# A change to a kernel

A Trainium2 kernel in raw Bass. Each change is traced through the code before it is run; then its result is given, and at the end why.

## The inputs

From the reference program:

~~~python
D_MODEL = 1024
BATCH = 1
SEQ = 1024
DEPTH = 1
N_MIXERS = 2
MLSTM_HEADS = 4
MLSTM_DK = 128
MLSTM_DV = D_MODEL // MLSTM_HEADS
MLSTM_CHUNK = 128
QK_WIDTH = MLSTM_HEADS * MLSTM_DK
V_WIDTH = MLSTM_HEADS * MLSTM_DV
N_GATE_COLS = 4 * MLSTM_HEADS
MLSTM_IN_WIDTH = 2 * QK_WIDTH + 2 * V_WIDTH + N_GATE_COLS
FORGET_BIAS = 3.0
POOL_WINDOWS = (2, 4, 8, 16)
POOL_GROUPS = len(POOL_WINDOWS)
POOL_GROUP_WIDTH = D_MODEL // POOL_GROUPS
D_FF = 4 * D_MODEL
PLE_DIM = 256
N_MLSTM_LAYERS = (DEPTH + N_MIXERS - 1) // N_MIXERS
N_POOL_LAYERS = DEPTH // N_MIXERS
EPS = 1e-6
RWKV_HEADS = 8
RWKV_HEAD_DIM = 64
RWKV_WIDTH = RWKV_HEADS * RWKV_HEAD_DIM
DECAY_LORA = 64
ICLR_LORA = 64
GN_EPS = 64e-5
ATT_HEADS = 8
ATT_HEAD_DIM = 64
ATT_WIDTH = ATT_HEADS * ATT_HEAD_DIM
KV_LATENT = 128
IDX_HEADS = 8
IDX_HEAD_DIM = 64
TOPK_MAX = 256
Q_BLOCK = 128
NUM_BUCKETS = 32
MAX_DISTANCE = 128
NORM_EPS = 1e-6
N_SHIFT = 3 * RWKV_WIDTH + DECAY_LORA + ICLR_LORA
N_IN = sum(COL_SIZES)
def setup_inputs(seed=0):
    out = dict(first_inputs(seed))
    for name, value in second_inputs(seed + 1).items():
        if name != "x":
            out[name + "_2"] = value
    return out
def setup_inputs(seed=0):
    import zlib
    import numpy as np
    out = dict(_drawn_inputs(seed))
    spreads = {}
    factors = {'norm_ple': 8.0,
     'ple_gate_b': 8.0,
     'ada_b_2': 5.023,
     'norm_g_2': 4.541,
     'w2_2': 5.173,
     'a0_2': 2.76,
     'k_k_2': 74.681,
     'k_a_2': 3.061,
     'lnx_g_2': 58.431,
     'lnx_b_2': 200.0,
     'kv_norm_g_2': 8.0,
     'w_uk_2': 4.048,
     'rel_bias_2': 23.42}
    for name, (base, spread) in spreads.items():
        noise = np.random.default_rng([zlib.crc32(name.encode()), seed]).standard_normal(out[name].shape)
        drawn = base * np.exp(spread * noise) if base else spread * noise
        out[name] = __import__('jax').numpy.asarray(drawn.astype(out[name].dtype))
    for name, factor in factors.items():
        out[name] = (out[name] * factor).astype(out[name].dtype)
    return out
~~~

## The kernel

This version passes the check below. Parts that the changes do not touch are left out, as marked.

~~~python
import numpy as np
import concourse.bass as bass
from concourse import mybir
from concourse.alu_op_type import AluOpType as ALU
F32 = mybir.dt.float32
F32R = mybir.dt.float32r
ACT = mybir.ActivationFunctionType
AX = mybir.AxisListType.X
P = 128
T = 1024
D = 1024
HALF = 512
KT = D // P
# ... lines 14 to 34 left out
PARAMS = [("norm_mix", 8), ("norm_mlp", 8), ("norm_ple", 8), ("norm_final", 8), ("head_norm", 8),
          ("ple_gate_b", 8), ("c", 8), ("ada_b", 24), ("norm_g", 8), ("mu", 13), ("w0", 4), ("a0", 4),
          ("k_k", 4), ("k_a", 4), ("r_k", 4), ("lnx_g", 4), ("lnx_b", 4), ("kv_norm", 1),
          ("final_g", 8), ("b_gates", 1)]
# ... lines 39 to 42 left out
CONSTS = [("ident", 128), ("ones", 128), ("head_ones", 128), ("causal", 128), ("mask_fwd", 128),
# ... lines 44 to 55 left out
def constant_tile():
# ... lines 57 to 61 left out
    put("ident", (i == j).astype(np.float32))
    put("ones", np.ones((P, P), np.float32))
    put("head_ones", (i // RL == j // RL).astype(np.float32))
    put("causal", np.where(j <= i, 0.0, FAR).astype(np.float32))
# ... lines 66 to 108 left out
def half(hf):
    return slice(hf * HALF, (hf + 1) * HALF)
class Stream:
    def __init__(self, nc, m, name):
        S = new_semaphore(nc)
# ... lines 114 to 120 left out
    def loads(self, sp, weights, units, others=None):
# ... lines 122 to 135 left out
    def hi(self, act, n, s):
        act.wait_ge(self.loaded[s], (n - s) * 8 + 16)
        act.wait_ge(self.products, n * 2)
        self.nc.scalar.copy(self.m.w_hi[:, s, :], self.m.w_raw[:, s, :]).then_inc(self.hi_ready, 1)
    def his(self, act, units):
        act.wait_ge(self.loaded[0], 16)
        self.nc.scalar.copy(self.m.w_hi[:, 0, :], self.m.w_raw[:, 0, :]).then_inc(self.hi_ready, 1)
# ... lines 143 to 158 left out
    def half_products(self, pe, n, s, hf, tiles):
        m, nc = self.m, self.nc
        for k, (bank, xh, xl, first, final) in enumerate(tiles):
# ... lines 162 to 165 left out
            last = nc.tensor.matmul(out, m.w_lo[:, s, w], m.rounded(xh, half(hf)), start=False, stop=final)
# ... lines 167 to 179 left out
    def drain(self, eng, hf, units, take, credit=2, per_unit=None):
# ... lines 181 to 218 left out
class Units:
    def __init__(self, nc, m, name, halves):
        S = new_semaphore(nc)
# ... lines 222 to 230 left out
    def hi(self, act, n):
        act.wait_ge(self.loaded[n % SLOTS], 16 * (n // SLOTS + 1))
        self.nc.scalar.copy(self.m.hi4[:, n % SLOTS, :], self.m.raw4[:, n % SLOTS, :]).then_inc(self.hi_ready, 1)
# ... lines 234 to 243 left out
    def half_product_at(self, pe, n, bank, hi_at, lo_at, ready=None):
# ... lines 245 to 255 left out
    def half_product(self, pe, n, bank, hf, hi, lo, taken, before, ready=None):
# ... lines 257 to 271 left out
def load_scan_rows(sp, m, d, c, q):
    src = m.d["scan_rows"][q, scan_row(d, c):scan_row(d, c) + MH].rearrange("r t -> (r t)")
    sp.dma_start(m.tmp[:, 2 * q + d, :], src.partition_broadcast(P)).then_inc(m.rows_loaded[q][d], 16)
def scan_mask(nc, m, u):
    d = SCAN_UNITS[u][0]
    mask = m.const("mask_bwd" if d else "mask_fwd").unsqueeze(1).to_broadcast([P, MH, L])
    nc.gpsimd.tensor_tensor(m.tmp[:, 4 + d, :].rearrange("p (h t) -> p h t", h=MH), m.tmp[:, d, :].rearrange("p (h t) -> p h t", h=MH),
                            mask, ALU.add).then_inc(m.masked, 1)
def scan_decays(nc, m, act, u):
# ... lines 281 to 283 left out
    for h in range(MH):
        a = m.tmp[:, 4 + d, h * L:(h + 1) * L]
        ins = nc.scalar.activation(a, a, ACT.Exp, bias=m.gcols[:, 0, r + h:r + h + 1], scale=-1.0)
    ins.then_inc(m.decay_ready, 1)
def mlstm_front(nc, m):
    S = new_semaphore(nc)
    earlier = len(IN_USE)
# ... lines 291 to 310 left out
    gates = m.tmp[0:16, 0:2, :]
    rows = [m.tmp[0:64, n, 0:256] for n in range(8)]
# ... lines 313 to 330 left out
    with nc.Block() as block:
# ... lines 332 to 388 left out
        def _(pe):
            def turn_values(n):
                pe.wait_ge(taken, 2 * n + 2)
                for hf in range(2):
                    if n > V1:
                        pe.wait_ge(v_copied, 2 * (n - V1) + hf - 1)
                    for c in range(4):
                        last = nc.tensor.transpose(m.ps[:, 6 + hf, c * P:(c + 1) * P],
                                                   m.chunk(VSLOT + n % 4, slice(hf * HALF + c * P, hf * HALF + (c + 1) * P)), m.const("ident"))
                    last.then_inc(v_turned, 1)
            def turn_keys(c):
# ... lines 400 to 403 left out
                for h in range(MH):
                    last = nc.tensor.transpose(m.ps[:, 6 + c % 2, h * P:(h + 1) * P],
                                               m.chunk(QK + MH + h, slice(c * L, (c + 1) * L)), m.const("ident"))
                last.then_inc(k_turned, 1)
            def squares_summed(k):
                if k == 1:
                    pe.wait_ge(consts_loaded, 16)
                if 1 <= k < 3:
                    pe.wait_ge(all_added, k)
                    nc.tensor.matmul(m.ps[:, 5 + k, :], m.const("ones"), even[:, half(k - 1)], start=True, stop=True
# ... lines 414 to 425 left out
            for n in range(2, FRONT):
# ... lines 427 to 437 left out
                if n == 11:
                    pe.wait_ge(v_copied, 16)
                    pe.wait_ge(exp_ready, 4)
                    for q, r in enumerate((g, w, em)):
                        nc.tensor.transpose(m.ps[:, 6, 64 * q:64 * q + 64], r, m.const("ident")[0:64, 0:64]
                                            ).then_inc(turned, 1)
        @block.scalar
        def _(act):
            def rounded_x(k):
                act.wait_ge(x_loaded[k], 16)
                nc.scalar.mul(m.rounded(XF + k), m.chunk(XR + k), m.par("norm_mix", k)).then_inc(x_hi, 1)
# ... lines 449 to 454 left out
            nc.scalar.copy(m.gcols[:, 0, 0:1], m.chunk(QK, slice(0, 1)))
# ... lines 456 to 468 left out
            for n in range(2, FRONT):
# ... lines 470 to 485 left out
                if V1 <= v < K1:
                    for hf in range(2):
                        act.wait_ge(v_turned, 2 * (v - V1) + hf + 1)
                        h, part = divmod(v - V1, 2)
                        nc.scalar.copy(m.values[:, 4 * hf:4 * hf + 4, h, part * P:(part + 1) * P],
# ... lines 491 to 495 left out
                if n >= Q1:
                    c = 2 * (n - Q1) + 1
                    act.wait_ge(k_turned, c + 1)
                    nc.scalar.copy(m.ktok(c), m.ps[:, 6 + c % 2, :]).then_inc(k_copied[1], 1)
# ... lines 500 to 614 left out
def mlstm_scan(nc, m):
# ... lines 616 to 618 left out
    mxb = [m.tmp[:, d, :] for d in range(2)]
    qi = [m.tmp[:, 2 + d, :] for d in range(2)]
    arg = [m.tmp[:, 4 + d, :] for d in range(2)]
    prob = [m.tmp[:, 6 + d, :] for d in range(2)]
# ... lines 623 to 627 left out
    S = new_semaphore(nc)
    earlier = len(IN_USE)
# ... lines 630 to 650 left out
    with nc.Block() as block:
# ... lines 652 to 670 left out
        def _(pool):
            for u, (d, c, s) in enumerate(units):
# ... lines 673 to 683 left out
        def _(act):
            def take_heads(u):
                d, c, _ = units[u]
                act.wait_ge(den_ready, u + 1)
                for h in range(MH):
                    nc.scalar.mul(head_sum(c, h), num_bank(h), den[:, MH * d + h:MH * d + h + 1]).then_inc(first_taken, 1)
            for u, (d, c, s) in enumerate(units):
# ... lines 691 to 694 left out
                if s < NC - 1:
                    for h in range(MH):
                        r = scan_row(d, c) + h
                        ins = nc.scalar.mul(wv[d][:, h, :], m.values[:, c, h, :], m.gcols[:, 1, r:r + 1])
# ... lines 699 to 706 left out
            for k in range(OG_EARLY):
                nc.scalar.mul(m.rounded(OX + k), m.chunk(ORAW + k), m.par("norm_mix", k)).then_inc(m.o_hi, 1)
        @block.tensor
        def _(pe):
# ... lines 711 to 726 left out
            for u, (d, c, s) in enumerate(units):
# ... lines 728 to 749 left out
        def _(dve):
# ... lines 751 to 790 left out
            for u, (d, c, s) in enumerate(units):
# ... lines 792 to 827 left out
class Mlp:
    def __init__(self, nc, m, x_loaded):
        S = new_semaphore(nc)
# ... lines 831 to 877 left out
    def c12(self, o):
        return self.m.tmp[:, 2 + o, :]
# ... lines 880 to 925 left out
def block_one_tail(nc, m):
    S = new_semaphore(nc)
# ... lines 928 to 966 left out
    R = [m.tmp[:, hf, :] for hf in range(2)]
    sq = [m.tmp[:, 2 + q, :] for q in range(2)]
    sq4 = [m.tmp[:, q, :] for q in (2, 3, 6, 7)]
    S1 = [m.tmp[:, 4 + hf, :] for hf in range(2)]
    S2 = [m.tmp[:, 6 + hf, :] for hf in range(2)]
    acc = [m.tmp[:, 6 + q, :] for q in range(2)]
# ... lines 973 to 978 left out
    ckv_r = [m.tmp[:, 2 + hf, :] for hf in range(2)]
# ... lines 980 to 992 left out
    with nc.Block() as block:
        @block.sync
        def _(sp):
# ... lines 996 to 1004 left out
            def after_attention_unit(i):
# ... lines 1006 to 1017 left out
                elif i == 10:
                    sp.wait_ge(bias_stored, 16)
                    sp.dma_start(m.d["bias_copies"], m.d["bias_rows"].unsqueeze(1).to_broadcast([AH, P, NDIST])
# ... lines 1021 to 1108 left out
        def _(pe):
# ... lines 1110 to 1113 left out
            def token_sums(bank, tile):
                return nc.tensor.matmul(m.ps[:, bank, :], m.const("ones"), tile, start=True, stop=True)
            def turn_heads(f):
                for hf in range(2):
# ... lines 1118 to 1121 left out
                    for c in range(4):
                        last = nc.tensor.transpose(m.ps[:, 4 + q % 4, c * P:(c + 1) * P],
                                                   m.chunk(HS + 4 * hf + c, slice(f * P, (f + 1) * P)), m.const("ident"))
# ... lines 1125 to 1132 left out
            def ada_columns(f):
                pe.wait_ge(ada_added, 8 * f)
                pe.wait_ge(mlp.taken, taken_before(f) + 2 * PAIRS + 1)
                for c in range(2):
                    for t in range(4):
                        ins = nc.tensor.matmul(m.ps[:, PAIRS, 4 * c + t:4 * c + t + 1], acc[c][:, t * P:(t + 1) * P],
                                               m.const("ones")[:, 0:1], start=True, stop=True)
                ins.then_inc(ada_turned, 1)
            def block_sum(tile, t, col):
                return nc.tensor.matmul(m.ps[:, 6, col:col + 1], tile[:, t * P:(t + 1) * P], m.const("ones")[:, 0:1],
                                        start=True, stop=True)
            def block_spread(bank, stat, t, col):
                return nc.tensor.matmul(m.ps[:, bank, t * P:(t + 1) * P], stat[:, col:col + 1].to_broadcast([P, P]),
                                        m.const("ident"), start=True, stop=True)
# ... lines 1147 to 1193 left out
            def mlp_product(s):
# ... lines 1195 to 1198 left out
                for k in range(4):
# ... lines 1200 to 1203 left out
                    nc.tensor.matmul(out, mlp.ring_hi(s)[:, w], mlp.hi(f, i, k), start=first, stop=False, skip_group_check=onto)
                    nc.tensor.matmul(out, mlp.ring_hi(s)[:, w], mlp.lo(f, i, k), start=False, stop=False, skip_group_check=onto)
                    last = nc.tensor.matmul(out, mlp.ring_lo(s)[:, w], mlp.hi(f, i, k), start=False, stop=(k == 3), skip_group_check=onto)
                last.then_inc(mlp.products, 1)
            for s in range(MP):
                f, i, o = where(s)
                if s == 3:
                    pe.wait_ge(h_gated, 2 * KT)
                    for hf in range(2):
                        pe.wait_ge(x_added, 2 * KT - 3 + hf)
                        token_sums(6 + hf, S1[hf]).then_inc(summed, 1)
# ... lines 1215 to 1231 left out
            def gate_sums(k):
# ... lines 1233 to 1237 left out
                for t in (2 * (k % 2), 2 * (k % 2) + 1):
                    ins = block_sum(S1[h], t, 4 * h + t)
# ... lines 1240 to 1249 left out
            def join_sums(hf):
                def issue(k):
# ... lines 1252 to 1254 left out
                    if k < 4:
                        block_sum(S2[hf], k, k)
                        ins = block_sum(S1[hf], k, 4 + k)
# ... lines 1258 to 1287 left out
            def turn(bank, chunk, hf, done):
                for t in range(4):
                    last = nc.tensor.transpose(m.ps[:, bank, t * P:(t + 1) * P],
                                               m.chunk(chunk, slice(hf * HALF + t * P, hf * HALF + (t + 1) * P)), m.const("ident"))
# ... lines 1292 to 1303 left out
            def after_unit(i):
                hf, u = divmod(i, NA)
                if u == 2:
                    pe.wait_ge(ckv_squared, hf + 1)
                    nc.tensor.matmul(m.ps[:, 4, :], m.const("ones"), ckv_r[hf], start=True, stop=True).then_inc(ckv_summed, 1)
# ... lines 1309 to 1330 left out
        def _(act):
            def make_and_square(j):
# ... lines 1333 to 1336 left out
                nc.scalar.mul(m.chunk(*to), x, m.par("norm_mlp", k)).then_inc(mlp.x_made, 1)
                if 2 <= k:
                    act.wait_ge(x_added, 2 * k + hf - 3)
                nc.scalar.activation(sq[hf] if k else S1[hf], x, ACT.Square).then_inc(x_squared, 1)
            def weights_hi(s):
# ... lines 1342 to 1354 left out
                nc.scalar.copy(mlp.ring_hi(s), mlp.weights_raw(s)).then_inc(mlp.w_hi, 1)
            def operand_hi(t):
# ... lines 1357 to 1375 left out
                nc.scalar.copy(mlp.hi(f, i, o), mlp.raw(f, i, o)).then_inc(mlp.op_hi, 1)
# ... lines 1377 to 1385 left out
            def keep_bank(f, i, o):
# ... lines 1387 to 1399 left out
                nc.scalar.copy(to, bank).then_inc(mlp.copied, 1)
            def second_input(e):
# ... lines 1402 to 1410 left out
                nc.scalar.mul(m.rounded(*n2_place(k, hf)[0]), x, m.par("norm_ple", k)).then_inc(n2_hi, 1)
            def second_square(e):
# ... lines 1413 to 1419 left out
                nc.scalar.activation(S1[hf] if e in (0, 4) else sq4[e % 4], m.chunk(TX + k, half(hf)), ACT.Square).then_inc(x2_squared, 1)
# ... lines 1421 to 1435 left out
            def rounded_heads(f):
                for hf in range(2):
                    act.wait_ge(h_gated, 2 * f + hf + 1)
                    nc.scalar.copy(m.rounded(GH_T + f, half(hf)), m.chunk(GL_T + f, half(hf))).then_inc(g_hi, 1)
            for k in range(OG_EARLY, KT):
                nc.scalar.mul(m.rounded(OX + k), m.chunk(ORAW + k), m.par("norm_mix", k)).then_inc(o_hi, 1)
# ... lines 1442 to 1508 left out
            def squares(i):
# ... lines 1510 to 1514 left out
                nc.scalar.activation(sq[0] if u else S1[hf], x, ACT.Square).then_inc(x3_squared, 1)
# ... lines 1516 to 1522 left out
            def take_absorbed(hf, h):
# ... lines 1524 to 1526 left out
                nc.scalar.mul(m.chunk(QABS + h, half(hf)), m.ps[:, 6, :], 0.125).then_inc(qabs_emptied[0], 1)
            def join_copies(hf):
                for q, tile in enumerate((S2[hf], S1[hf])):
                    act.wait_ge(j_spread, 2 * hf + q + 1)
                    nc.scalar.copy(tile, m.ps[:, 7 - q, :]).then_inc(j_copied, 1)
# ... lines 1532 to 1535 left out
            nc.scalar.copy(m.rounded(PWH, n=2), m.chunk(PW, n=2)).then_inc(p_hi, 1)
            nc.scalar.copy(m.rounded(PHI, n=2), m.chunk(PR, n=2)).then_inc(p_hi, 1)
# ... lines 1538 to 1552 left out
            for i in range(2 * NA):
# ... lines 1554 to 1569 left out
                if i == 8:
                    act.wait_ge(bias_ready, 1)
                    nc.scalar.copy(brow, m.ps[0:AH, 5, 0:NDIST]).then_inc(bias_copied, 1)
# ... lines 1573 to 1577 left out
        def _(pool):
            def add_square(j, before, squared, added):
                k, hf = divmod(j - before, 2)
                if k:
                    pool.wait_ge(squared, 2 * k + hf + 1)
                    nc.gpsimd.tensor_tensor(S1[hf], S1[hf], sq[hf], ALU.add).then_inc(added, 1)
# ... lines 1584 to 1589 left out
            def add_second_square(e):
                k, hf = X2_ORDER[e]
                if e not in (0, 4):
# ... lines 1593 to 1595 left out
                    nc.gpsimd.tensor_tensor(S1[hf], S1[hf], sq4[e % 4], ALU.add).then_inc(x2_added, 1)
# ... lines 1597 to 1626 left out
            def add_square_of_second_half(i):
                u = i - KT
                if u > 0:
                    pool.wait_ge(x3_squared, 2 * i + 1)
                    pool.wait_ge(s1_added, KT - 1 + u - 1)
                    nc.gpsimd.tensor_tensor(S1[1], S1[1], sq[0], ALU.add).then_inc(s1_added, 1)
# ... lines 1633 to 1660 left out
        def _(dve):
# ... lines 1662 to 1807 left out
            for n in range(W0):
# ... lines 1809 to 1820 left out
                if n in (2, 3):
                    for c in range(4 * n - 8, 4 * n - 4):
                        hc = m.chunk(HS + c).rearrange("p (h v) -> p h v", h=MH)
                        nc.vector.tensor_tensor(hc, hc, ss[:, c * MH:(c + 1) * MH].unsqueeze(2).to_broadcast([P, MH, DV]),
# ... lines 1825 to 1934 left out
            def add_square(u):
                if u:
# ... lines 1937 to 1939 left out
                    nc.vector.tensor_tensor(S1[0], S1[0], sq[0], ALU.add).then_inc(s1_added, 1)
# ... lines 1941 to 1960 left out
            def residual(hf, k):
# ... lines 1962 to 1964 left out
                nc.vector.scalar_tensor_tensor(x, x, m.par("norm_final", k), S1[hf], ALU.mult, ALU.mult).then_inc(res_ready, 1)
# ... lines 1966 to 2053 left out
def select_and_project(nc, m):
    S = new_semaphore(nc)
# ... lines 2056 to 2080 left out
    S1 = m.xtra[:, 0:T + 1]
# ... lines 2082 to 2093 left out
    with nc.Block() as block:
# ... lines 2095 to 2136 left out
        def _(pool):
            def mix(n):
# ... lines 2139 to 2141 left out
                nc.gpsimd.tensor_tensor(dst, dst, S1[:, 0:T], ALU.add).then_inc(shifted, 1)
# ... lines 2143 to 2184 left out
        def _(pe):
# ... lines 2186 to 2194 left out
            def head_sums(done):
                for hf in range(2):
                    nc.tensor.matmul(m.ps[:, 4 + hf, :], m.const("head_ones"), X[:, half(hf)], start=True, stop=True
# ... lines 2198 to 2231 left out
        def _(act):
            def drain_mixed(j):
# ... lines 2234 to 2242 left out
                nc.scalar.mul(dst[:, half(hf)], m.ps[:, j % 4, :], rest_mu[:, unit:unit + 1]).then_inc(mixed_raw, 1)
                nc.scalar.mul(S1[:, 1 + hf * HALF:1 + (hf + 1) * HALF], m.ps[:, j % 4, :], m.par("mu", unit)).then_inc(taken, 1)
            def drain_plain(j):
# ... lines 2246 to 2249 left out
                nc.scalar.activation(m.tmp[:, i % 2, :], m.ps[:, j % 4, :], HN_FUNCS[HN_ORDER[n]]).then_inc(taken, 1)
                act.wait_ge(taken, j + 1)
                act.dma_start(m.d["hn_out"][HN_ORDER[n], hf], m.tmp[:, i % 2, :]).then_inc(stored[i % 2], 16)
# ... lines 2253 to 2257 left out
            for i, (b, h) in enumerate(index_units):
# ... lines 2259 to 2266 left out
            for j in range(HALVES):
# ... lines 2268 to 2281 left out
                if p is not None:
# ... lines 2283 to 2285 left out
                    nc.scalar.mul(KK, K, m.par("k_k", p)).then_inc(kk_raw, 1)
# ... lines 2287 to 2311 left out
                if p is not None:
                    act.wait_ge(shifted, key_mix(p) + 1)
                    act.wait_ge(k_ready, p + 1)
                    nc.scalar.mul(X, R, m.par("r_k", p)).then_inc(rr_ready, 1)
# ... lines 2316 to 2318 left out
                    nc.scalar.mul(W, W, -1.0).then_inc(neg_ready, 1)
# ... lines 2320 to 2329 left out
        def _(dve):
# ... lines 2331 to 2347 left out
            for i, (b, h) in enumerate(index_units):
# ... lines 2349 to 2357 left out
                if h == AH - 1:
                    dve.wait_ge(relu_used, i + 1)
                    nc.vector.tensor_tensor(acc[:, n - P:n], acc[:, n - P:n], m.const("causal"), ALU.add).then_inc(masked, 1)
            dve.wait_ge(relu_used, NI)
            nc.vector.memset(S1[:, 0:1], 0.0).then_inc(consts_ready, 1)
# ... lines 2363 to 2390 left out
def sparse_attention(nc, m):
    S = new_semaphore(nc)
# ... lines 2393 to 2419 left out
    with nc.Block() as block:
        @block.sync
        def _(sp):
            for g, dst in enumerate((RK, RV, RB)):
# ... lines 2424 to 2434 left out
        def _(pe):
# ... lines 2436 to 2448 left out
            def turn(u):
# ... lines 2450 to 2453 left out
                for kb in range(b + 1):
                    last = nc.tensor.transpose(m.ps[:, 4 + kb // 4, (kb % 4) * P:(kb % 4 + 1) * P],
                                               s[u % 4][:, kb * P:(kb + 1) * P], m.const("ident"))
                last.then_inc(turned, 1)
            def outputs(k):
# ... lines 2459 to 2478 left out
                for q in range(2):
                    last = nc.tensor.matmul(m.ps[64 * q:64 * q + 64, pair_bank(k), P:2 * P],
                                            recip[k % 2][:, q:q + 1].to_broadcast([P, 64]), m.const("ident"), start=True, stop=True)
# ... lines 2482 to 2494 left out
        def _(act):
# ... lines 2496 to 2501 left out
            def copy_spread(k):
                act.wait_ge(o_ready, k + 1)
                if values_with(k):
                    block_of, half_of = values_with(k)
                    nc.scalar.copy(value_tile(block_of)[:, 256 * half_of:256 * half_of + 256], m.ps[:, pair_bank(k), 256:512]
# ... lines 2507 to 2509 left out
                nc.scalar.copy(spread[k % 2], m.ps[:, pair_bank(k), P:2 * P]).then_inc(spread_copied, 1)
            exp(0)
            act.wait_ge(v_made, 1)
            nc.scalar.copy(value_tile(0), m.ps[:, 6, :]).then_inc(v_taken[0], 1)
            exp(1)
            for u, (b, h) in enumerate(units):
# ... lines 2516 to 2518 left out
                nc.scalar.copy(pt[u % 4][:, 0:P * (b + 1)], m.psflat[:, 4 * HALF:4 * HALF + P * (b + 1)]).then_inc(copied, 1)
# ... lines 2520 to 2525 left out
        def _(pool):
            for b in range(NB):
# ... lines 2528 to 2534 left out
                nc.gpsimd.tensor_tensor(bsel[b % 2][:, :, 256 - w:], bwin[:, :, 256 - w:],
                                        sel[:, n - w:n].unsqueeze(1).to_broadcast([P, AH, w]), ALU.add).then_inc(biased, 1)
        @block.vector
        def _(dve):
            nc.vector.memset(sel0[:, 0:P], 0.0)
            nc.vector.tensor_scalar(sel0[:, P:2 * P], m.const("causal"), -1.0, DROP, ALU.is_lt, ALU.mult).then_inc(sel_ready, 1)
# ... lines 2541 to 2586 left out
def rwkv_scan(nc, m):
    S = new_semaphore(nc)
# ... lines 2589 to 2608 left out
    eye = m.const("eye2")
# ... lines 2610 to 2649 left out
    with nc.Block() as block:
# ... lines 2651 to 2666 left out
        def _(pe):
            def chunk_products(i):
                for par in range(2):
# ... lines 2670 to 2672 left out
                    for p in range(RP):
                        for q, g in enumerate((RB, RK)):
# ... lines 2675 to 2679 left out
            def turn(i):
                A, B = banks(i)
                for par in range(2):
                    pe.wait_ge(mats_masked, 4 * i + par + 1)
                    for p in range(RP):
                        for q, g in enumerate((RB, RK)):
                            last = nc.tensor.matmul(m.ps[tile64(par ^ q), A + par, p * P:(p + 1) * P],
                                                    m.chunk(g + p, chunk_cols(2 * i + par)), m.const("ident"),
# ... lines 2688 to 2844 left out
        def _(pool):
# ... lines 2846 to 2849 left out
            lv = m.const("level0t").unsqueeze(1).to_broadcast([P, RP, RL])
            for i in range(NPAIR):
# ... lines 2852 to 2855 left out
                for n, (par, hh) in enumerate(((0, 0), (0, 1), (1, 0), (1, 1))):
# ... lines 2857 to 2863 left out
                nc.gpsimd.tensor_tensor(invt.rearrange("p (a b) -> p a b", b=RL), x0.rearrange("p (a b) -> p a b", b=RL),
                                        eye.unsqueeze(1).to_broadcast([P, 2 * RP, RL]), ALU.add).then_inc(invt_ready, 1)
# ... lines 2866 to 2874 left out
        def _(act):
# ... lines 2876 to 2879 left out
            def state_output(c):
                act.wait_ge(rs_ready, c + 1)
                nc.scalar.copy(m.chunk(RC, chunk_cols(c), n=RP), by_pair(m.ps[:, 6, 0:256])).then_inc(rs_copied, 1)
            for i in range(NPAIR):
# ... lines 2884 to 2887 left out
                for par in range(2):
                    nc.scalar.copy(m.chunk((RB, RK)[par], slice(i * P, (i + 1) * P), n=RP), by_pair(m.ps[:, A + par, :])
                                   ).then_inc(tok_copied, 1)
                act.wait_ge(turned, 4 * i + 4)
                nc.scalar.copy(ra_tok.rearrange("p (b x) -> p b x", b=2), m.ps[:, B:B + 2, 0:256]).then_inc(tok_copied, 1)
                for par in range(2):
                    k = tile64(1 - par)
                    nc.scalar.copy(all_values(2 * i + par, k), by_head(m.ps[k, B:B + 2, 256:512])).then_inc(tok_copied, 1)
                if i:
                    state_output(2 * i - 1)
                for h in range(2):
                    act.wait_ge(g_ready, 2 * i + h + 1)
                    nc.scalar.copy(g_s[:, 256 * h:256 * h + 256], m.ps[:, rows_bank(i, h), 0:256]).then_inc(g_copied, 1)
                for par in range(2):
                    act.wait_ge(wt_ready, 2 * i + par + 1)
                    nc.scalar.copy(wt[:, i % 2, par, :, :], by_pair(m.ps[:, B + par, 0:256])).then_inc(wt_copied, 1)
                if i < 4:
                    act.wait_ge(attn_gated, i + 1)
                    nc.scalar.copy(m.rounded(YB_HI + i), m.chunk(YB + i)).then_inc(attn_hi, 1)
                for h in range(2):
                    act.wait_ge(uv_ready, 2 * i + h + 1)
                    nc.scalar.copy(uv[:, i % 2, 256 * h:256 * h + 256], m.ps[:, rows_bank(i, h), 0:256]).then_inc(uv_copied, 1)
# ... lines 2910 to 2912 left out
        def _(dve):
# ... lines 2914 to 2917 left out
            def mask_products(i):
                ra = m.const("mask_ra").unsqueeze(1).to_broadcast([P, RP, P])
                for n, (par, hh) in enumerate(((0, 0), (0, 1), (1, 0), (1, 1))):
# ... lines 2921 to 2923 left out
            def first_inverse(i):
                for h in range(2):
                    dve.wait_ge(y1, 2 * LEVELS * i + h + 1)
                    nc.vector.tensor_tensor(by_head(inv[:, 256 * h:256 * h + 256]), by_head(m.ps[:, rows_bank(i, h), 0:256]),
                                            eye.unsqueeze(1).to_broadcast([P, RP, RL]), ALU.add).then_inc(first_rows, 1)
            def mask_level(i, l, h):
                lv = blocks(m.const("levels")[:, l * RL:(l + 1) * RL], l, 0).unsqueeze(1).to_broadcast([P, RP, RL >> (l + 1), 1 << l])
# ... lines 2931 to 2960 left out
            def add_state_and_output(c):
# ... lines 2962 to 2964 left out
                nc.vector.tensor_tensor(st, st, m.pl[:, :, c:c + 1].to_broadcast([P, RP, RL]), ALU.mult
# ... lines 2966 to 2991 left out
F_GA, F_X, F_Z, F_BONUS, F_HI = 0, 8, 12, 8, 20
# ... lines 2993 to 3005 left out
def finish_outputs(nc, m, out):
    S = new_semaphore(nc)
# ... lines 3008 to 3013 left out
    meaned, centred, squared, summed, var, rooted = [S("gn_" + x) for x in ("mean", "centred", "squared", "summed", "var", "rooted")]
    inverse, normed, bonus_ready, gn_sum, gn_gated = S("gn_inverse"), S("gn_normed"), S("bonus_biased"), S("gn_bonus_added"), S("gn_gated")
    y_hi, y_lo = S("rwkv_hi"), S("rwkv_lo")
    taken, merged, m_hi, m_lo = S("finish_bank_taken"), S("merged"), S("merged_hi"), S("merged_lo")
    o_squared, o_added, o_summed, o_var, o_rooted = S("out_squared"), S("out_square_added"), S("out_summed"), S("out_variance"), S("out_rooted")
    o_inverse, o_scaled, o_stored = S("out_inverse"), S("out_scaled"), S("out_stored")
    gsq = [m.chunk(F_GA + n // 2, half(n % 2)) for n in range(N)]
# ... lines 3021 to 3027 stand in the diff
    def pair_product(pe, j, n, out_chunk, hf, hi, lo, ready=None, tiles=range(4)):
        s, nn = n % SLOTS, out_chunk % 2
        if 0 in tiles:
            pe.wait_ge(st.lo_ready, n + 1)
            if j >= 8:
                pe.wait_ge(taken, j - 7)
            else:
# ... lines 3035 to 3045 left out
    with nc.Block() as block:
        @block.sync
        def _(sp):
# ... lines 3049 to 3055 left out
            sp.wait_ge(summed, N)
            for k in range(KT):
                load_projected(sp, m, 21 + k, F_GA + k, ga_loaded[k])
            for n in range(SLOTS, 2 * PASS):
                st.load(sp, n, finish_weights(m, n))
            sp.wait_ge(gn_gated, N)
            for k in range(KT):
# ... lines 3063 to 3072 stand in the diff
            for n, (p, hf) in enumerate(unit):
                nc.tensor.matmul(m.ps[:, n, :], m.const("head_ones"), rwkv(p, hf), start=True, stop=True).then_inc(meaned, 1)
            for n in range(N):
                pe.wait_ge(squared, n + 1)
                nc.tensor.matmul(m.ps[:, n, :], m.const("head_ones"), gsq[n], start=True, stop=True).then_inc(summed, 1)
            for c in range(KT):
                for hf in range(2):
                    j = 2 * c + hf
                    pair_product(pe, j, c // 2, c, hf, YB_HI, YB_LO)
            for tiles in (range(3), range(3, 4)):
                for c in range(2):
                    for hf in range(2):
                        pair_product(pe, JA + 2 * c + hf, PASS, c, hf, F_HI, RC,
                                     (lambda k: pe.wait_ge(y_lo, 2 * k + hf + 1)) if c == 0 else None, tiles)
# ... lines 3087 to 3104 stand in the diff
                    last = nc.tensor.matmul(m.ps[:, 6 + hf, t * P:(t + 1) * P], stat[hf][:, t:t + 1].to_broadcast([P, P]),
                                            m.const("ident"), start=True, stop=True)
                last.then_inc(o_spread, 1)
            for i in range(2 * KT):
                hf, u = divmod(i, KT)
                n, j = 2 * PASS + i, JO + i
                pe.wait_ge(st.lo_ready, n + 1)
                pe.wait_ge(taken, j - 3 if i >= 4 else j - 7)
                for k in range(KT):
                    if i == 0 or i == KT:
                        pe.wait_ge(m_lo, 2 * k + hf + 1)
                    w, o, s = slice(k * P, (k + 1) * P), m.ps[:, j % 4, :], n % SLOTS
                    hi, lo = MERGED_HI[k], GB_AT[k]
# ... lines 3118 to 3131 stand in the diff
                act.wait_ge(bonus_loaded[p], 32)
                b = m.chunk(F_BONUS + p)
                nc.scalar.activation(b, b, ACT.Identity, bias=m.par("lnx_b", p)).then_inc(bonus_ready, 1)
            def rounded_rwkv(n):
                p, hf = unit[n]
                act.wait_ge(gn_gated, n + 1)
                nc.scalar.copy(m.rounded(F_HI + p, half(hf)), rwkv(p, hf)).then_inc(y_hi, 1)
            def rounded_merged(c):
                for hf in range(2):
                    act.wait_ge(merged, 2 * c + hf + 1)
                    nc.scalar.copy(m.rounded(MERGED_HI[c], half(hf)), m.chunk(GB_AT[c], half(hf))).then_inc(m_hi, 1)
            def square_out(i):
# ... lines 3144 to 3146 left out
                if u and before:
                    act.wait_ge(o_added, before)
                nc.scalar.activation(osq[u % 2] if u else S1[hf], m.chunk(F_X + u, half(hf)), ACT.Square).then_inc(o_squared, 1)
            def last_root(hf):
                act.wait_ge(o_var, hf + 1)
                nc.scalar.activation(stat[hf], stat[hf], ACT.Sqrt).then_inc(o_rooted, 1)
            st.hi(act, 0)
            for n, (p, hf) in enumerate(unit):
# ... lines 3155 to 3174 left out
                    st.hi(act, 2 * PASS + c - 4)
            rounded_merged(KT - 1)
            st.hi(act, 2 * PASS + 2)
            st.hi(act, 2 * PASS + 3)
            for i in range(2 * KT):
                if i + 4 < 2 * KT:
                    st.hi(act, 2 * PASS + i + 4)
# ... lines 3182 to 3188 stand in the diff
                p, hf = unit[n]
                pool.wait_ge(normed, n + 1)
                pool.wait_ge(bonus_ready, p + 1)
                nc.gpsimd.tensor_tensor(rwkv(p, hf), rwkv(p, hf), m.chunk(F_BONUS + p, half(hf)), ALU.add).then_inc(gn_sum, 1)
            def gate_rwkv(n):
                p, hf = unit[n]
                pool.wait_ge(gn_sum, n + 1)
                if n == 0:
                    pool.wait_ge(z_loaded, 64)
                nc.gpsimd.tensor_tensor(rwkv(p, hf), rwkv(p, hf), m.chunk(F_Z + p, half(hf)), ALU.mult).then_inc(gn_gated, 1)
            def add_merged(c):
                for hf in range(2):
                    pool.wait_ge(taken, JA + 2 * c + hf + 1)
                    g = m.chunk(GB_AT[c], half(hf))
# ... lines 3203 to 3209 stand in the diff
                    nc.gpsimd.tensor_tensor(S1[hf], S1[hf], osq[u % 2], ALU.add).then_inc(o_added, 1)
            st.lo(pool, 0)
            st.lo(pool, 1)
            st.lo(pool, 2)
            st.lo(pool, 3)
            for n in range(N):
                add_bonus(n)
# ... lines 3217 to 3223 left out
                    add_merged(c - 1)
                if c in (4, 5):
                    st.lo(pool, 2 * PASS + c - 4)
            add_merged(KT - 1)
            st.lo(pool, 2 * PASS + 2)
            st.lo(pool, 2 * PASS + 3)
            for i in range(2 * KT):
# ... lines 3231 to 3236 stand in the diff
                c, hf = divmod(j, 2)
                g = m.chunk(GB_AT[c], half(hf))
                dve.wait_ge(st.products, j + 1)
                nc.vector.tensor_tensor(g, m.ps[:, j % 8, :], g, ALU.mult).then_inc(taken, 1)
            def rest_of_rwkv(n):
                p, hf = unit[n]
                dve.wait_ge(y_hi, n + 1)
# ... lines 3244 to 3251 left out
            for n, (p, hf) in enumerate(unit):
# ... lines 3253 to 3259 left out
            for n, (p, hf) in enumerate(unit):
# ... lines 3261 to 3286 left out
            def last_variance(hf):
                dve.wait_ge(o_summed, hf + 1)
                nc.vector.tensor_scalar(stat[hf], m.ps[:, 4 + hf, 0:4], 1.0 / D, EPS, ALU.mult, ALU.add).then_inc(o_var, 1)
            def last_inverse(hf):
                dve.wait_ge(o_rooted, hf + 1)
                nc.vector.reciprocal(stat[hf], stat[hf]).then_inc(o_inverse, 1)
            def scaled(hf, k):
                x = m.chunk(F_X + k, half(hf))
                dve.wait_ge(o_spread, hf + 1)
                nc.vector.scalar_tensor_tensor(x, x, m.par("final_g", k), m.ps[:, 6 + hf, :], ALU.mult, ALU.mult).then_inc(o_scaled, 1)
            for i in range(2 * KT):
                hf, u = divmod(i, KT)
                j = JO + i
                x = m.chunk(F_X + u, half(hf))
# ... lines 3301 to 3303 left out
                nc.vector.scalar_tensor_tensor(x, m.ps[:, j % 4, :], m.mod[:, 16 + u:17 + u], x, ALU.mult, ALU.add).then_inc(taken, 1)
                if i == KT + 1:
                    last_variance(0)
                if i == KT + 2:
                    last_inverse(0)
                if i > KT + 3:
                    for k in range(2 * (i - KT - 4), 2 * (i - KT - 3)):
# ... lines 3311 to 3317 stand in the diff
          ("w_pgate", (8, P, 1024)), ("w_ple", (8, P, 256)), ("w_ada", (KT, P, 3 * D)),
          ("w_att", (10, P, 1024)), ("w_hn", (HN_UNITS, P, 1024)), ("w_pab", (2, PASS, P, 1024)),
          ("w_o", (8, P, 1024)), ("w_ukT", (P, 4, P)), ("w_uv", (P, 512)), ("w_lora", (RP, P, 2 * P)),
          ("rel_bias", (32, AH))]
SCRATCH = [("gates", (4, NC, MH, L)), ("ends", (64, 2)), ("mprev", (64,)), ("scan_rows", (2, 64, L)),
           ("decay", (64,)), ("bias_rows", (AH, NDIST)), ("bias_copies", (AH, P, NDIST)), ("bonus", (8, P, HALF)), ("residual", (KT, P, T)),
           ("hn_out", (HN_UNITS, 2, P, HALF)), ("scan_in", (5 * RP, P, T)),
           ("mlp_hi", (TURNS, P, 2, T)), ("mlp_lo", (TURNS, P, 2, T))]
def build(nc, stop=None):
# ... lines 3327 to 3347 left out
        def chunk(c, cols=slice(None), rows=slice(None), n=None, plus=None):
            store, k = stores[c // 8], c % 8
            if n is not None:
                return store[rows, k:k + n, cols]
            return store[rows, k if plus is None else plus + k, cols]
        return chunk
    m.chunk, m.rounded = view(regions), view(regions_r)
    m.tmp = sb("tmp", [P, 8, HALF])
    m.xtra = sb("xtra", [P, 3 * HALF])
    m.rmix = m.xtra[:, 0:T]
    m.params = sb("par", [P, NPARAM])
# ... lines 3359 to 3364 left out
    m.ps = nc.alloc_psum_tensor("ps", [P, 8, HALF], F32)
# ... lines 3366 to 3368 left out
    m.tflat = m.tmp[:].rearrange("p a b -> p (a b)")
# ... lines 3370 to 3375 left out
    m.const = lambda name: m.consts[:, CCOL[name]:CCOL[name] + dict(CONSTS)[name]]
    m.par = lambda name, k: m.params[:, PCOL[name] + k:PCOL[name] + k + 1]
# ... lines 3378 to 3401 left out
def layout(inp):
# ... lines 3403 to 3413 left out
    src = {"norm_mix": "norm_mix", "norm_mlp": "norm_mlp", "norm_ple": "norm_ple", "norm_final": "norm_final",
           "head_norm": "mlstm_head_norm", "ple_gate_b": "ple_gate_b", "c": "c_2", "ada_b": "ada_b_2",
           "norm_g": "norm_g_2", "mu": "shift_mu_2", "w0": "w0_2", "a0": "a0_2", "k_k": "k_k_2", "k_a": "k_a_2",
           "r_k": "r_k_2", "lnx_g": "lnx_g_2", "lnx_b": "lnx_b_2", "kv_norm": "kv_norm_g_2", "final_g": "final_g_2"}
    par = np.zeros((P, NPARAM), np.float32)
# ... lines 3419 to 3456 left out
~~~

## The check

Each version is built for the chip and then run in the instruction-level simulator with its race detector on. The run must end, and the outputs must be finite and agree with the reference within bounds. A version can fail by a data race, a semaphore race, a deadlock, NaN or inf, wrong values, a read of memory that it has not written, or a refusal by the build. The simulator fills memory that was never written with NaN and refuses most reads of bytes that still belong to an earlier tile. The race detector takes semaphore waits and drains, with what follows from them, as order. Queue order serves between TensorE's matmuls and transposes, except in the row-tile case below; on another engine it does not order a compute instruction's write after an earlier compute instruction's read, whatever the distance. It also counts as data races, when nothing orders them, two engines on one PSUM bank and 32-partition quadrant, reads included; two matmuls from different row tiles of one tiling mode into one bank and quadrant; and two Pool instructions in which different Q7 cores both read or both write the same 16 partitions, the cores being counted from each operand's start partition. A wait on an engine's compute instruction covers its earlier compute instructions. Most reads of SBUF or PSUM bytes last written under another tensor's name are refused, padding included.

## Change 1, to the kernel above

~~~diff
--- before.py
+++ after.py
@@ -3021,7 +3021,8 @@
     rt = [m.tmp[:, n, :] for n in range(N)]
     osq = [m.tmp[:, q, :] for q in range(2)]
     S1 = [m.tmp[:, 2 + hf, :] for hf in range(2)]
-    o_spread = S("out_spread")
+    o_spread, o_spread_copied, o_gained, o_scaled_too = S("out_spread"), S("out_spread_copied"), S("out_gained"), S("out_scaled_by_pool")
+    factors, POOL_TILES = m.tmp[:, 4, :], (0,)
     stat = [m.gcols[:, 2, 4 * hf:4 * hf + 4] for hf in range(2)]
     def rwkv(p, hf):
         return m.chunk(RC + p, half(hf))
@@ -3063,10 +3064,15 @@
                 sp.dma_start(m.chunk(F_X + k), m.d["residual"][k]).then_inc(x_loaded[k], 16)
             for n in range(2 * PASS, st.units):
                 st.load(sp, n, finish_weights(m, n))
-            for hf in range(2):
-                for k in range(KT):
-                    sp.wait_ge(o_scaled, hf * KT + k + 1)
-                    sp.dma_start(out[k][:, half(hf)], m.chunk(F_X + k, half(hf))).then_inc(o_stored, 16)
+            for k in range(KT):
+                sp.wait_ge(o_scaled, k + 1)
+                sp.dma_start(out[k][:, half(0)], m.chunk(F_X + k, half(0))).then_inc(o_stored, 16)
+            for k in (1, 2, 3, 4, 5, 0, 6, 7):
+                if k in POOL_TILES:
+                    sp.wait_ge(o_scaled_too, k + 1)
+                else:
+                    sp.wait_ge(o_scaled, KT + k)
+                sp.dma_start(out[k][:, half(1)], m.chunk(F_X + k, half(1))).then_inc(o_stored, 16)
             sp.wait_ge(o_stored, 16 * 2 * KT)
         @block.tensor
         def _(pe):
@@ -3087,18 +3093,27 @@
             for c in range(2, KT):
                 for hf in range(2):
                     pair_product(pe, JA + 2 * c + hf, PASS + c // 2, c, hf, F_HI, RC)
-            def last_sums(hf):
-                pe.wait_ge(o_added, KT - 1 if hf == 0 else 2 * KT - 3)
-                if hf:
-                    pe.wait_ge(o_squared, 2 * KT)
+            def first_sums():
+                pe.wait_ge(o_added, KT - 1)
                 for t in range(4):
-                    w = slice(t * P, (t + 1) * P)
-                    last = nc.tensor.matmul(m.ps[:, 4 + hf, t:t + 1], S1[hf][:, w], m.const("ones")[:, 0:1],
-                                            start=True, stop=(hf == 0))
-                    if hf:
-                        last = nc.tensor.matmul(m.ps[:, 4 + hf, t:t + 1], osq[1][:, w], m.const("ones")[:, 0:1],
-                                                start=False, stop=True)
+                    last = nc.tensor.matmul(m.ps[:, 4, t:t + 1], S1[0][:, t * P:(t + 1) * P], m.const("ones")[:, 0:1],
+                                            start=True, stop=True)
                 last.then_inc(o_summed, 1)
+            def sums_onto(tile, final):
+                for t in range(4):
+                    last = nc.tensor.matmul(m.ps[:, 5, t:t + 1], tile[:, t * P:(t + 1) * P], m.const("ones")[:, 0:1],
+                                            start=False, stop=final, skip_group_check=True)
+                if final:
+                    last.then_inc(o_summed, 1)
+            def second_sums(k):
+                if k == 1:
+                    nc.tensor.matmul(m.ps[:, 5, 0:4], m.const("ident"), m.const("causal")[:, 0:1].to_broadcast([P, 4]),
+                                     start=True, stop=False, skip_group_check=True)
+                    pe.wait_ge(o_added, 2 * KT - 4)
+                    sums_onto(S1[1], False)
+                if k == 6:
+                    pe.wait_ge(o_squared, 2 * KT - 1)
+                    sums_onto(osq[0], False)
             def last_spread(hf):
                 pe.wait_ge(o_inverse, hf + 1)
                 for t in range(4):
@@ -3118,14 +3133,22 @@
                     nc.tensor.matmul(o, m.hi4[:, s, w], m.rounded(hi, half(hf)), start=(k == 0), stop=False)
                     nc.tensor.matmul(o, m.hi4[:, s, w], m.rounded(lo, half(hf)), start=False, stop=False)
                     last = nc.tensor.matmul(o, m.lo4[:, s, w], m.rounded(hi, half(hf)), start=False, stop=(k == KT - 1))
+                    if i == 2 * KT - 1:
+                        second_sums(k)
                 last.then_inc(st.products, 1)
                 if i == KT + 1:
                     pe.wait_ge(taken, JO)
-                    last_sums(0)
+                    first_sums()
                 if i == KT + 3:
                     last_spread(0)
-            last_sums(1)
+            pe.wait_ge(o_squared, 2 * KT)
+            sums_onto(osq[1], True)
             last_spread(1)
+            pe.wait_ge(o_scaled, KT)
+            for t in range(4):
+                last = nc.tensor.matmul(m.ps[:, 6, t * P:(t + 1) * P], stat[1][:, t:t + 1].to_broadcast([P, P]),
+                                        m.const("ident"), start=True, stop=True)
+            last.then_inc(o_spread, 1)
         @block.scalar
         def _(act):
             def bonus_bias(p):
@@ -3182,7 +3205,12 @@
                 square_out(i)
                 if i == KT + 1:
                     last_root(0)
+                if i >= KT + 3 and i - KT - 3 in POOL_TILES:
+                    k = i - KT - 3
+                    nc.scalar.mul(m.chunk(F_X + k, half(1)), m.chunk(F_X + k, half(1)), m.par("final_g", k)).then_inc(o_gained, 1)
             last_root(1)
+            act.wait_ge(o_spread, 3)
+            nc.scalar.copy(factors, m.ps[:, 6, :]).then_inc(o_spread_copied, 1)
         @block.gpsimd
         def _(pool):
             def add_bonus(n):
@@ -3203,7 +3231,7 @@
                     nc.gpsimd.tensor_tensor(g, g, m.chunk(F_GA + c, half(hf)), ALU.add).then_inc(merged, 1)
             def add_square(i):
                 hf, u = divmod(i, KT)
-                if u and i < 2 * KT - 1:
+                if u and i < 2 * KT - 2:
                     pool.wait_ge(o_squared, i + 1)
                     if u > 1:
                         pool.wait_ge(o_added, (KT - 1) * hf + u - 1)
@@ -3231,6 +3259,11 @@
                 if i + 4 < 2 * KT:
                     st.lo(pool, 2 * PASS + i + 4)
                 add_square(i)
+            pool.wait_ge(o_spread_copied, 1)
+            for k in POOL_TILES:
+                x = m.chunk(F_X + k, half(1))
+                pool.wait_ge(o_gained, k + 1)
+                nc.gpsimd.tensor_tensor(x, x, factors, ALU.mult).then_inc(o_scaled_too, 1)
         @block.vector
         def _(dve):
             def take_attention(j):
@@ -3311,7 +3344,7 @@
                         scaled(0, k)
             last_variance(1)
             last_inverse(1)
-            for k in range(KT):
+            for k in range(len(POOL_TILES), KT):
                 scaled(1, k)
 INPUTS = [("xT", (KT, P, T)), ("pT", (2, P, T)), ("params", (P, NPARAM)), ("consts", (P, NCONST)),
           ("hot", (32, NDIST)), ("w_in", (25, P, 1024)), ("w_out", (8, P, 1024)), ("w_mlp", (64, P, 1024)),
~~~

### Trace

1. Hunks in order.
- H1: semaphores `o_spread_copied`, `o_gained`, `o_scaled_too`; `factors = m.tmp[:, 4, :]` (alias of `rt[4]`); `POOL_TILES = (0,)`.
- H2: SP stores; half 1 in order 1,2,3,4,5,0,6,7, waiting on `o_scaled >= KT + k` or `o_scaled_too >= 1`.
- H3: `last_sums` becomes `first_sums` (bank 4), `sums_onto` and `second_sums` (bank 5, columns 0:4).
- H4: `second_sums(k)` inside unit i=15; final `sums_onto(osq[1])`; a second spread of `stat[1]` into bank 6, `o_spread` reaches 3.
- H5: ACT multiplies chunk `F_X + 0`, half 1, by `final_g` in place at i=11; ACT copies bank 6 to `factors`.
- H6: Pool `add_square` stops at i=13.
- H7: Pool multiplies chunk `F_X + 0`, half 1, by `factors`.
- H8: DVE `scaled(1, k)` for k=1..7.

2. Counts. `o_added`: i=1..7 give 1..7, i=9..13 give 8..12. PE waits `2 * KT - 4` = 12, the final value; S1[1] then holds the squares of u=0..5. `o_squared >= 15` is the square of i=14 (u=6) in `osq[0]`; `>= 16` is u=7 in `osq[1]`. All eight squares are summed once. `o_scaled`: half 0 gives 1..8, `scaled(1, k)` gives 8+k, matching `sp.wait_ge(o_scaled, KT + k)`. Tile 0 is stored after `o_scaled_too >= 1`. Sixteen stores make 256.

3. Can `square_out` wait for an add that no longer exists? The line is `act.wait_ge(o_added, before)`; `before` is defined in lines left out. A write into `osq[u % 2]` must follow the add two units earlier: i=14 follows the add of i=12 (count 11), i=15 follows i=13 (count 12). Both counts are still reached. The removed add (i=14, count 13) read `osq[0]`, which no later square rewrites.

4. Deadlock within unit 15? At k=1 PE waits `o_added >= 12`: add of i=13, needing the square of i=13, needing DVE's take of unit 13, needing `st.products` of unit 13, issued earlier. At k=6 it needs the square of i=14, from unit 14's products, also earlier. DVE at i=12..14 runs `scaled(0, k)`, waiting `o_spread >= 1`, issued by PE at i=11. After the loop: `o_squared >= 16` follows take 15; `o_summed` 2, `o_var` 2, `o_rooted` 2, `o_inverse` 2, `o_spread` 2; `o_scaled >= 8` comes from i=15; `o_spread` 3, copy, Pool. No cycle.

5. Bank 5 accumulation. The clearing matmul uses `ident` as weights and column 0 of `causal` broadcast to [128, 4]. `np.where(j <= i, 0.0, FAR)` gives 0.0 in column 0 if i indexes rows; its use as `acc[:, n - P:n] + causal` agrees. With `start=True` it clears the bits of bank 5 and writes zeros in columns 0:4, setting those bits. The Trainium skill, "PSUM — Partial Sum Buffer", states that a matmul without the first flag adds where the bit is set, and warns that another first flag in the same bank would clear the bits. The interleaved `start=(k == 0)` matmuls target `j % 4`, banks 0..3; bank 5 gets no other start until the sums finish. Each column receives three additions. The broadcast moving operand is an SBUF fp32 access with step 0 in a later dim, partitions from dim 0; fp32 out to PSUM. The earlier DVE reader of bank 5 is covered by `pe.wait_ge(taken, JO)` at i=9.

6. Bank 6 rewrite. DVE's readers `scaled(0, 0..7)` end at `o_scaled` = 8; `pe.wait_ge(o_scaled, KT)` precedes the four matmuls. `scaled(1, k)` reads bank 7, a different bank. ACT reads bank 6 after `act.wait_ge(o_spread, 3)`. `stat[1]` was covered by `pe.wait_ge(o_inverse, 2)` in `last_spread(1)`. DVE's wait `o_spread >= 2` is met by PE increments in queue order. This place is ordered.

7. `factors`. Earlier users of `rt[4]` belong to the group norm; ACT waited on `merged` and, through `o_spread` 3, on DVE work far later. Pool reads after `o_spread_copied >= 1`. Operands are SBUF, [128, 512], all starting at partition 0, so the Q7 cores match. Pool's write of `x` follows `o_gained >= 1`, and the store follows `o_scaled_too`.

8. The new ACT multiply, at i = KT + 3 = 11, k=0: `nc.scalar.mul(m.chunk(F_X + k, half(1)), m.chunk(F_X + k, half(1)), ...)`, with no wait of its own. It reads and writes chunk 8, columns 512:1024.
- Writer before it: DVE's `scalar_tensor_tensor` at i=8, incrementing `taken`. `square_out(8)` must wait on that (lines left out), and it precedes the multiply on ACT, so the read is ordered.
- Reader before it: `nc.scalar.activation(... S1[hf], m.chunk(F_X + u, half(hf)), ACT.Square)` at i=8, on ACT itself, completion `o_squared` = 9. The multiply writes these bytes. Queue order on ACT does not order a write after an earlier read, so a semaphore chain is needed.

9. Which waits has ACT made between the square at i=8 and the multiply at i=11?
- `act.wait_ge(o_added, before)` in `square_out(11)`: u=3 writes `osq[1]`, last read by the add of i=9, count 8. That add is `pool.wait_ge(o_squared, i + 1)` = 10, the completion of ACT's square at i=9. A wait on an engine's compute instruction covers its earlier compute instructions, so the square at i=8 is complete. Chain: square 8, square 9, Pool add 9, `o_added` 8, ACT wait, multiply.
- Is `before` at least 8 at i=11? Its definition is left out, but the passing version needs `osq[1]` written at i=11 after Pool's read at i=9, and the printed wait on `o_added` is the wait in that function that gives it. Among the other ACT waits, `last_root(0)` at i=9 waits `o_var >= 1`, behind `o_added >= 7`, which reaches only `o_squared` 8, one short. `st.hi` waits on loads, which free slots through products of units up to 11, behind `taken` at most unit 8 and `o_summed`; these do not reach square 9. The order on `osq[1]` therefore comes from `o_added >= 8`, which closes the hazard. The offset `KT + 3` is the first trip at which this holds.

10. Values. Tile 0, half 1: x times `final_g`, times the inverse root spread, the same product as `scaled`, with different rounding order only. The square was taken before the gain. The fp32 sum order changes slightly. Space: three more semaphores, no new tensor; the semaphore total cannot be formed from the printed lines.

11. Removed waits. `o_added >= 13` is replaced by `>= 12` plus `o_squared >= 15`; `o_squared >= 16` is kept. PE's read of `osq[0]` at k=6 follows ACT's write at i=14; Pool's last read of it (i=12) is only a read. `scaled(1, 0)` carried `o_spread >= 2`, which `scaled(1, 1)` repeats. DVE's `last_variance(1)` on bank 5 waits `o_summed >= 2`, the last bank 5 matmul.

12. Weighing. No fault is found. The riskiest new access is the unguarded in-place multiply on ACT at i=11 after ACT's own read at i=8; `act.wait_ge(o_added, before)` in `square_out`, reaching `pool.wait_ge(o_squared, i + 1)` of the add at i=9, closes it. Next in risk are the builder's acceptance of the broadcast moving operand, and the grouped bank 5 accumulation. The version is expected to pass.

Verdict before the run: it passes the check (chance of passing: 80 in 100).

### Result

The version passed the check. It also gave the right result on a Trainium2 chip.

## Why change 1 passed

A near version failed with a data race:

~~~text
PsumBankConflict: PSUM bank conflict (core 0): Activation READ(ps) and the earlier DVE READ(ps) both use PSUM bank 7, partitions 0-31, and nothing orders them: the earlier instruction is DVE instruction #2485 and engine Activation is only synchronized with DVE instructions through #2479.
[cut]
~~~

From that version to this one:

~~~diff
--- before.py
+++ after.py
@@ -3023,5 +3023,5 @@
     S1 = [m.tmp[:, 2 + hf, :] for hf in range(2)]
     o_spread, o_spread_copied, o_gained, o_scaled_too = S("out_spread"), S("out_spread_copied"), S("out_gained"), S("out_scaled_by_pool")
-    factors, POOL_TILES = m.tmp[:, 4, :], (0, 1)
+    factors, POOL_TILES = m.tmp[:, 4, :], (0,)
     stat = [m.gcols[:, 2, 4 * hf:4 * hf + 4] for hf in range(2)]
     def rwkv(p, hf):
@@ -3068,9 +3068,9 @@
                 sp.wait_ge(o_scaled, k + 1)
                 sp.dma_start(out[k][:, half(0)], m.chunk(F_X + k, half(0))).then_inc(o_stored, 16)
-            for n, k in enumerate((2, 3, 4, 0, 5, 6, 1, 7)):
+            for k in (1, 2, 3, 4, 5, 0, 6, 7):
                 if k in POOL_TILES:
                     sp.wait_ge(o_scaled_too, k + 1)
                 else:
-                    sp.wait_ge(o_scaled, KT + k - 1)
+                    sp.wait_ge(o_scaled, KT + k)
                 sp.dma_start(out[k][:, half(1)], m.chunk(F_X + k, half(1))).then_inc(o_stored, 16)
             sp.wait_ge(o_stored, 16 * 2 * KT)
@@ -3145,4 +3145,9 @@
             sums_onto(osq[1], True)
             last_spread(1)
+            pe.wait_ge(o_scaled, KT)
+            for t in range(4):
+                last = nc.tensor.matmul(m.ps[:, 6, t * P:(t + 1) * P], stat[1][:, t:t + 1].to_broadcast([P, P]),
+                                        m.const("ident"), start=True, stop=True)
+            last.then_inc(o_spread, 1)
         @block.scalar
         def _(act):
@@ -3205,6 +3210,6 @@
                     nc.scalar.mul(m.chunk(F_X + k, half(1)), m.chunk(F_X + k, half(1)), m.par("final_g", k)).then_inc(o_gained, 1)
             last_root(1)
-            act.wait_ge(o_spread, 2)
-            nc.scalar.copy(factors, m.ps[:, 7, :]).then_inc(o_spread_copied, 1)
+            act.wait_ge(o_spread, 3)
+            nc.scalar.copy(factors, m.ps[:, 6, :]).then_inc(o_spread_copied, 1)
         @block.gpsimd
         def _(pool):
~~~

The place most open to failure is ACT's copy of the half-1 spread into `factors`. DVE's `scaled(1, k)` reads `m.ps[:, 6 + hf, :]`, bank 7, once `o_spread` reaches 2.

The near version had `act.wait_ge(o_spread, 2)` and then `nc.scalar.copy(factors, m.ps[:, 7, :])`. ACT and DVE were released by the same increment onto the same bank, with no wait between them. The message names an Activation read and a DVE read of bank 7, partitions 0-31; they are likely this copy and one `scaled(1, k)`.

The rule comes from the check and from the Trainium skill, "PSUM — Partial Sum Buffer": two engines on one bank and quadrant collide, reads against reads included, and colliding readers mostly get wrong data. Message and page agree. The near version on a chip: not run.

This version spreads `stat[1]` a second time, into bank 6. `pe.wait_ge(o_scaled, KT)` places those four matmuls after `scaled(0, 0..7)`, DVE's last reads of bank 6. `act.wait_ge(o_spread, 3)` places the copy after the matmuls. DVE's bank 7 reads also stand in the passing kernel, where the copy is on another bank.

The trace in hindsight. Step 6 decided it: bank 6 for ACT, bank 7 for `scaled(1, k)`, with `pe.wait_ge(o_scaled, KT)` and `act.wait_ge(o_spread, 3)`. One remark in step 10 is wrong, without effect on the verdict: `scaled` also multiplies by `final_g` first and by the spread second, so the order of rounding is the same. Step 12 ranked the in-place multiply at i=11 as riskiest; the near version's fault lay in the bank read by the copy.

Steps 3, 8 and 9 rested on left-out lines: the value of `before` and the `taken` wait in `square_out`. Step 5 assumed that `i` indexes rows of `causal`; step 7 asserted the `rt[4]` order loosely. The result settles these: the detector found no race, the build accepted the broadcast operand and three more semaphores, the simulator accepted the bank 5 group, and the chip run gave right values.

To carry over. When a change gives a second engine a read of PSUM data that another engine already reads, check whether both touch the same bank and quadrant after the same semaphore value, since two reads collide too. If a bank is reused for a second copy, find the wait that puts the rewrite after its last reader.
